# A change to a kernel

A Trainium2 kernel in raw Bass. Each change is traced through the code before it is run; then its result is given, and at the end why.

## The inputs

From the reference program:

~~~python
D_MODEL = 1024
BATCH = 1
SEQ = 256
DEPTH = 2
CHUNK = 64
N_A_LAYERS = DEPTH // 2
N_B_LAYERS = DEPTH - N_A_LAYERS
N_DENSE_LAYERS = (DEPTH + 1) // 2
N_MOE_LAYERS = DEPTH // 2
A_HEADS = 8
A_HEAD_DIM = D_MODEL // A_HEADS
A_WIDTH = A_HEADS * A_HEAD_DIM
A_CONV = 4
A_IN_COLS = 4 * A_WIDTH + 2 * A_HEADS
B_Q_HEADS = 16
B_KV_HEADS = 4
B_HEAD_DIM = 64
B_GROUP = B_Q_HEADS // B_KV_HEADS
WINDOW = 128
WINDOW_CHUNKS = WINDOW // CHUNK
BAND = (WINDOW_CHUNKS + 1) * CHUNK
REL_BUCKETS = 32
REL_MAX_DIST = 128
D_FF = 2816
N_EXPERTS = 8
TOP_K = 2
D_FF_EXPERT = 3584
MOE_BLOCK = 256
EPS = 1e-6
kernel_name = "hybrid_yoco_deltanet_swa_sink_moe"
_drawn_inputs = setup_inputs
def setup_inputs(seed: int = 0) -> dict:
    key = jax.random.key(seed)
    ks = iter(jax.random.split(key, 32))
    f32 = jnp.float32
    def nrm(shape, scale):
        return jax.random.normal(next(ks), shape, f32) * scale
    def gain(shape):
        return 1.0 + nrm(shape, 0.02)
    dt = jnp.exp(jax.random.uniform(next(ks), (N_A_LAYERS, A_HEADS), f32,
                                    math.log(1e-3), math.log(1e-1)))
    return {
        "x": nrm((BATCH, SEQ, D_MODEL), 1.0),
        "attn_norm_w": gain((DEPTH, D_MODEL)),
        "ffn_norm_w": gain((DEPTH, D_MODEL)),
        "a_w_in": nrm((N_A_LAYERS, D_MODEL, A_IN_COLS), D_MODEL ** -0.5),
        "a_conv_w": nrm((N_A_LAYERS, A_CONV, 3 * A_WIDTH), A_CONV ** -0.5),
        "a_a_log": jnp.log(jax.random.uniform(next(ks), (N_A_LAYERS, A_HEADS), f32, 1.0, 16.0)),
        "a_dt_bias": dt + jnp.log(-jnp.expm1(-dt)),
        "a_onorm_w": gain((N_A_LAYERS, A_HEAD_DIM)),
        "a_w_out": nrm((N_A_LAYERS, A_WIDTH, D_MODEL), A_WIDTH ** -0.5),
        "kv_norm_w": gain((D_MODEL,)),
        "w_kv": nrm((D_MODEL, 2 * B_KV_HEADS * B_HEAD_DIM), D_MODEL ** -0.5),
        "b_w_q": nrm((N_B_LAYERS, D_MODEL, B_Q_HEADS * B_HEAD_DIM), D_MODEL ** -0.5),
        "b_sinks": nrm((N_B_LAYERS, B_Q_HEADS), 0.5),
        "b_w_o": nrm((N_B_LAYERS, B_Q_HEADS * B_HEAD_DIM, D_MODEL), (B_Q_HEADS * B_HEAD_DIM) ** -0.5),
        "rel_bias": nrm((REL_BUCKETS, B_Q_HEADS), 0.5),
        "ffn_w_gate": nrm((N_DENSE_LAYERS, D_MODEL, D_FF), D_MODEL ** -0.5),
        "ffn_w_up": nrm((N_DENSE_LAYERS, D_MODEL, D_FF), D_MODEL ** -0.5),
        "ffn_w_down": nrm((N_DENSE_LAYERS, D_FF, D_MODEL), D_FF ** -0.5),
        "moe_router": nrm((N_MOE_LAYERS, D_MODEL, N_EXPERTS), D_MODEL ** -0.5),
        "moe_w_gate": nrm((N_MOE_LAYERS, N_EXPERTS, D_MODEL, D_FF_EXPERT), D_MODEL ** -0.5),
        "moe_w_up": nrm((N_MOE_LAYERS, N_EXPERTS, D_MODEL, D_FF_EXPERT), D_MODEL ** -0.5),
        "moe_w_down": nrm((N_MOE_LAYERS, N_EXPERTS, D_FF_EXPERT, D_MODEL), D_FF_EXPERT ** -0.5),
        "final_norm_w": gain((D_MODEL,)),
    }
def setup_inputs(seed=0):
    import zlib
    import numpy as np
    out = dict(_drawn_inputs(seed))
    spreads = {}
    factors = {'kv_norm_w': 4.477, 'b_sinks': 40.213, 'final_norm_w': 7.971}
    for name, (base, spread) in spreads.items():
        noise = np.random.default_rng([zlib.crc32(name.encode()), seed]).standard_normal(out[name].shape)
        drawn = base * np.exp(spread * noise) if base else spread * noise
        out[name] = __import__('jax').numpy.asarray(drawn.astype(out[name].dtype))
    for name, factor in factors.items():
        out[name] = (out[name] * factor).astype(out[name].dtype)
    return out
~~~

## The kernel

This version passes the check below. Parts that the changes do not touch are left out, as marked.

~~~python
import math
from contextlib import ExitStack
import numpy as np
import concourse.bass as bass
from concourse import mybir
F32 = mybir.dt.float32
F32R = mybir.dt.float32r
I32 = mybir.dt.int32
U32 = mybir.dt.uint32
ALU = mybir.AluOpType
ACT = mybir.ActivationFunctionType
AX = mybir.AxisListType
P = 128
T, D = 256, 1024
NT, KT = T // P, D // P
C = 64
NC = T // C
# ... lines 18 to 25 left out
FF, FS = 2816, 256
E, TOPK = 8, 2
FE, ES = 3584, 512
NF, NE = FF // FS, FE // ES
BLOCK = 128
OVER = TOPK * T // (BLOCK + 1)
ITEMS = E + OVER
EPS = 1e-6
LEVELS = 6
def bucket_table():
    rel = np.arange(RELS) - (2 * C + C - 1)
    nb = BUCKETS // 2
    exact = nb // 2
    dist = np.abs(rel)
    far = np.maximum(dist, 1).astype(np.float32)
    large = exact + (np.log(far / np.float32(exact)) / np.float32(math.log(MAX_DIST / exact))
                     * np.float32(nb - exact)).astype(np.int32)
    large = np.minimum(large, nb - 1)
    return np.where(rel > 0, nb, 0) + np.where(dist < exact, dist, large)
def constants():
    parts, at, off = [], {}, 0
    def add(name, a):
        nonlocal off
        full = np.zeros((P, a.shape[1]), np.float32)
        full[:a.shape[0]] = a
        at[name] = (off, a.shape[1])
        off += a.shape[1]
        parts.append(full)
    r = np.arange(P)
    same = (r[:, None] // C) == (r[None, :] // C)
# ... lines 56 to 61 stand in the diff
    add("upto", same & (r[:, None] <= r[None, :]))
    add("chunk_ones", same)
    for par in range(2):
        add(f"chunk{par}", np.broadcast_to(r[:, None] // C == par, (P, P)))
# ... lines 66 to 68 left out
    add("iota", np.broadcast_to(r[None, :], (P, P)))
# ... lines 70 to 75 left out
    hot = np.zeros((BUCKETS, RELS + 1))
    hot[bucket_table(), np.arange(RELS)] = 1.0
    add("bucket_hot", hot)
    return np.ascontiguousarray(np.concatenate(parts, axis=1).astype(np.float32)), at
class Chain:
    def __init__(self, eng, sem):
        self.eng, self.sem, self.base, self.n = eng, sem, 0, 0
# ... lines 83 to 92 left out
def trunk(nc, ins, consts, cat, out):
    ctx = ExitStack()
    with ctx:
        def sb(name, shape, dt=F32):
            return ctx.enter_context(nc.sbuf_tensor(name, shape, dt))
        def sem(name):
            return ctx.enter_context(nc.semaphore(name))
        slot0 = -(-nc.sbuf_base // 64) * 64
        slot_space = sb("slot_space", [P, 3 * KT * 512 + 16])
        slot = [nc.alloc_sbuf_tensor_at(f"weights{k}", [P, KT * 512], F32, offset=slot0 + 4 * k * KT * 512)
                for k in range(3)]
        h = sb("h", [P, NT, D])
        xt0 = -(-nc.sbuf_base // 64) * 64
        xt_space = sb("xt_space", [P, KT * T + 16])
        xt = nc.alloc_sbuf_tensor_at("xt", [P, KT, T], F32, offset=xt0)
        xn0 = -(-nc.sbuf_base // 64) * 64
        xn_space = sb("xn_space", [P, NT * D + 16])
        xn = nc.alloc_sbuf_tensor_at("xn", [P, NT, D], F32, offset=xn0)
        rows = [sb(f"norm_row{k}", [P, D]) for k in range(2)]
        cst = sb("cst", [P, consts.shape[1]])
        sm = sb("sm", [P, 832])
        router = sb("router", [P, KT, E])
        e_item = sb("e_item", [1, ITEMS + 1], I32)
        n_item = sb("n_item", [1, 1], I32)
        top_idx = sb("top_idx", [P, NT, 8], U32)
        ws0 = -(-nc.sbuf_base // 64) * 64
        ws = nc.alloc_sbuf_tensor_at("ws", [P, 28672], F32, offset=ws0)
        def rounded(name, words, at):
            return nc.alloc_sbuf_tensor_at(name, [P, words], F32R, offset=at)
        whi = [rounded(f"weights_hi{k}", 4096, ws0 + 4 * o_) for k, o_ in enumerate((20480, 16384, 8192))]
        wlo = [rounded(f"weights_lo{k}", 4096, ws0 + 4 * o_) for k, o_ in enumerate((24576, 12288, 4096))]
# ... lines 124 to 126 left out
        x0h = rounded("qkv_x_hi", KT * T, ws0 + 4 * 24064)
        x0l = rounded("qkv_x_lo", KT * T, xn0)
        hTh = rounded("hidden_hi", 512, ws0 + 4 * 1024)
        hTl = rounded("hidden_lo", 512, ws0 + 4 * 1536)
        xth = rounded("x_hi", KT * T, xt0)
        xtl = rounded("x_lo", KT * T, ws0 + 4 * 2048)
# ... lines 133 to 138 stand in the diff
            return cst[:, o:o + n]
        def view(t, off, *dims):
            n = 1
            for d in dims:
                n *= d
            v = t[:, off:off + n]
            if len(dims) == 2:
                return v.rearrange("p (a b) -> p a b", b=dims[1])
            if len(dims) == 3:
                return v.rearrange("p (a b c) -> p a b c", b=dims[1], c=dims[2])
            return v
# ... lines 150 to 154 left out
        d4 = [view(s, 0, 4, D) for s in slot]
        kq = view(ws, 0, 2, H, T)
        vT = view(ws, 4096, H, T)
        conv = view(ws, 6144, 2, T)
        sq = view(ws, 6656, 2, H, T)
# ... lines 160 to 178 left out
        S = view(ws, 27136, H, DH)
# ... lines 180 to 185 left out
        qT2 = view(ws, 2048, PAIRS, T)
        kT2 = view(ws, 4096, KVH, T)
        kN = view(ws, 14336, 2, T)
        vS = view(ws, 5120, NT, T)
        biasR = view(ws, 6144, PAIRS, BAND)
        bias = view(ws, 7680, PAIRS, BAND)
        sc = [view(ws, 9216 + 2048 * k, PAIRS, T) for k in range(2)]
        pT = [view(ws, 13312 + 512 * k, 4, P) for k in range(2)]
        Pm = view(ws, 2048, NT, P)
# ... lines 195 to 200 stand in the diff
        alog = view(sm, 120, 8)
        dtb = view(sm, 128, 8)
        beta = view(sm, 136, NT, 8)
# ... lines 204 to 208 left out
        kbs = view(sm, 280, NU)
        ssq = view(sm, 712, 2, NU)
        rkq = view(sm, 744, 2, NU)
# ... lines 212 to 217 stand in the diff
        sink = view(sm, 344, PAIRS)
        mxa = view(sm, 352, PAIRS)
        den = view(sm, 368, PAIRS)
# ... lines 221 to 229 left out
        wgt = view(sm, 492, NT, 8)
        pos = view(sm, 508, NT, 8)
# ... lines 232 to 236 left out
        ei = view(sm, 566, ITEMS + 1)
        posi = view(sm, 600, NT, ITEMS + 1)
        wi = view(sm, 640, NT, ITEMS + 2)
        posc = view(sm, 690, NT)
# ... lines 241 to 248 left out
        s_ss, s_rstd, s_xn, s_tp = sem("s_ss"), sem("s_rstd"), sem("s_xn"), sem("s_tp")
# ... lines 250 to 252 left out
        s_h = sem("s_h")
# ... lines 254 to 280 left out
            sem(n) for n in ("s_sc", "s_scb", "s_sub", "s_exp", "s_esk", "s_p", "s_pt", "s_pTc", "s_pv", "s_oT2"))
        s_aw = sem("s_aw")
        s_router, s_log, s_gd, s_ge, s_selr, s_posmm, s_items = (
# ... lines 284 to 289 stand in the diff
        s_out = sem("s_out")
        s_first, s_first_f = sem("s_first"), sem("s_first_f")
        PRE = [3, 3, 3]
# ... lines 293 to 302 left out
        moe = Mlp(m_g, m_u, m_t, m_d, m_act, m_hid, m_hT, m_hTl, NF, KT * ES)
# ... lines 304 to 309 left out
        def _(sp):
            sp.dma_start(h[:, :, :], ins["x"][0].rearrange("(t p) d -> p t d", p=P)).then_inc(s_x, 16)
            def load(k, dst, src, free=None, count=0):
                if free is not None:
                    sp.wait_ge(free, count)
                sp.dma_start(dst, src).then_inc(loaded[k], 16)
            sp.wait_ge(s_const, 16)
# ... lines 317 to 326 left out
            df = view(slot[2], 0, 2, D)
            def ffn_gu(k, w, s, free, count):
                load(k, gf[k], w[:, bass.ds(s * FS, FS)].rearrange("(k p) n -> p k n", p=P), free, count)
            def ffn_d(s, free, count):
                load(2, df, wd[bass.ds(s * FS, FS), :].rearrange("(k p) n -> p k n", p=P), free, count)
            ffn_gu(1, wu, 0, s_gate_mm, 4)
            sp.dma_start(first_gate, cols(wg, 0, FS)).then_inc(s_first_f, 16)
# ... lines 334 to 336 left out
            with sp.Fori(2, NF) as s:
# ... lines 338 to 345 left out
            sp.wait_ge(f_g, NF)
            sp.dma_start(view(first_chunk, 0, KT, ES), cols(mg[0], 0, ES)).then_inc(s_first, 16)
            load(0, g8[0], cols(ins["b_w_o"][0], 0, 512), s_vmm2, 1)
            load(1, g8[1], cols(ins["b_w_o"][0], 512, 512), s_qmm, 2)
# ... lines 350 to 355 stand in the diff
            def e_load(i, e, e1, last):
                def gu(k, w, x, f, s):
                    load(k, g8[k], w[bass.ds(x, 1), :, bass.ds(f * ES, ES)].rearrange("e (k p) n -> p (e k) n", p=P),
                         w_lo[k], s * 2 + 2 * NF)
                def dn(f, s):
                    load(2, d4[2],
                         md[bass.ds(e, 1), bass.ds(f * ES, ES), :].rearrange("e (k p) n -> p (e k) n", p=P),
                         w_lo[2], s * 2 + 2 * NF)
                with sp.Fori(2, NE) as f:
                    gu(0, mg, e, f, i * NE + f)
                    gu(1, mu, e, f, i * NE + f)
                    dn(f - 1, i * NE + (f - 1))
                if not last:
                    gu(0, mg, e1, 0, i * NE + NE)
                    gu(1, mu, e1, 0, i * NE + NE)
                dn(NE - 1, i * NE + (NE - 1))
                if not last:
                    gu(0, mg, e1, 1, i * NE + (NE + 1))
                    gu(1, mu, e1, 1, i * NE + (NE + 1))
                    load(2, d4[2],
                         md[bass.ds(e1, 1), 0:ES, :].rearrange("e (k p) n -> p (e k) n", p=P),
                         w_lo[2], i * (2 * NE) + (2 * NE + 2 * NF))
            with sp.Fori(0, n_more) as i:
                e = sp.value_load(e_item[0:1, bass.ds(i, 1)], min_val=0, max_val=E - 1)
                e1 = sp.value_load(e_item[0:1, bass.ds(i + 1, 1)], min_val=0, max_val=E - 1)
                e_load(i, e, e1, False)
            e = sp.value_load(e_item[0:1, bass.ds(n_more, 1)], min_val=0, max_val=E - 1)
            e_load(n_more, e, e, True)
            for t in range(NT):
                sp.wait_ge(s_xn, 2 * 5 + t + 1)
                sp.dma_start(out[0, t * P:(t + 1) * P, :], xn[:, t, :]).then_inc(s_out, 16)
            sp.wait_ge(s_out, 16 * NT)
        @block.gpsimd
        def _(pool):
# ... lines 390 to 398 left out
            half2 = K("minus_half")
            def norm_rstd(k):
                for t in range(NT):
                    pool.wait_ge(s_ss, 2 * k + t + 1)
                    rstd(rs[:, k, t:t + 1], ss[:, k, t:t + 1], half2[:, 0:1], s_rstd, 1.0 / D)
# ... lines 404 to 406 left out
            for c in range(1, 6):
                pool.wait_ge(q_hi, 2 * c)
                w_ = slice(2048, 4096)
                pool.tensor_tensor(qlo[c % 3][:, w_], slot[c % 3][:, w_], qhi[(c + 1) % 2][:, w_].bitcast(F32),
                                   ALU.subtract).then_inc(q_lop, 1)
# ... lines 412 to 415 left out
            pool.tensor_tensor(dbeta, many(K("eye64"), NU), wide(brk, C), ALU.mult).then_inc(s_dbeta, 1)
            pool.wait_ge(s_rkq, 1)
            pool.tensor_tensor(drq, many(K("eye64"), NU), wide(rkq[:, 1, :], C), ALU.mult).then_inc(s_dbeta, 1)
# ... lines 419 to 421 left out
            xg = xn[:, :, :].rearrange("p t (h d) -> p (t h) d", d=DH)
# ... lines 423 to 427 left out
            for k in range(1, 5):
                norm_rstd(k)
                if k == 1:
                    pool.wait_ge(s_browc, 1)
                    pool.dma_start(bias_rows.ap(), view(ws, 18432, RELS + 1)[0:QH, :]).then_inc(s_bdram, 16)
                    pool.wait_ge(s_bdram, 16)
                    for hp in range(2):
# ... lines 435 to 440 stand in the diff
            link = Chain(act, ach)
            names = [ins["attn_norm_w"][0:1, :], ins["ffn_norm_w"][0:1, :], None,
                     ins["attn_norm_w"][1:2, :], ins["ffn_norm_w"][1:2, :], None]
            names[2] = ins["kv_norm_w"].rearrange("(a n) -> a n", a=1)
            names[5] = ins["final_norm_w"].rearrange("(a n) -> a n", a=1)
            def row_load(k):
                if k >= 2:
                    act.wait_ge(s_xn, 2 * (k - 2) + 2)
                act.dma_start(rows[k % 2][:, :], names[k].to_broadcast([P, D])).then_inc(s_row[k % 2], 16)
            def squares(k, h_done=None, base=0, tiles=range(NT)):
                for t in tiles:
                    if h_done is not None:
# ... lines 453 to 456 left out
            def turned(k, groups=range(4)):
                if k not in NATIVE:
                    for g in groups:
                        t, q = divmod(g, 2)
                        act.wait_ge(s_tp, 4 * k + g + 1)
                        act.activation(view(xth, 0, KT, T)[:, 4 * q:4 * q + 4, t * P:(t + 1) * P],
                                       bank[6 + q][:, :].rearrange("p (a b) -> p a b", b=P),
                                       ACT.Copy).then_inc(s_xth, 1)
                    return
                for g in (0, 2):
                    act.wait_ge(s_tp, 4 * k + g + 1)
                    act.activation(xt[:, 0:4, (g // 2) * P:(g // 2 + 1) * P],
                                   bank[6][:, :].rearrange("p (a b) -> p a b", b=P), ACT.Copy).then_inc(s_xta, 1)
            xt_junk = view(ws, 0, D)
# ... lines 471 to 474 left out
            act.dma_start(wtail, w_in[0][:, 4 * D:4 * D + 16].rearrange("(k p) n -> p k n", p=P)).then_inc(s_tlin, 16)
# ... lines 476 to 480 left out
            for t in range(NT):
                act.wait_ge(s_xta, t + 1)
                act.wait_ge(s_xtv, t + 1)
                act.activation(view(x0h, 0, KT, T)[:, :, t * P:(t + 1) * P], xt[:, :, t * P:(t + 1) * P],
                               ACT.Copy).then_inc(s_x0h, 1)
            def q_round(c):
# ... lines 487 to 489 left out
                for j in range(2):
                    w_ = slice(2048 * j, 2048 * j + 2048)
                    act.activation(qhi[(c + 1) % 2][:, w_], slot[c % 3][:, w_], ACT.Copy).then_inc(q_hi, 1)
# ... lines 493 to 502 left out
            act.activation(beta, tail[:, :, 0:8], ACT.Exp, scale=-1.0).then_inc(s_bexp, 1)
# ... lines 504 to 507 left out
            act.activation(nx, nx, ACT.Ln, bias=K("one")).then_inc(s_soft, 1)
# ... lines 509 to 528 left out
            for lv in range(1, LEVELS):
                for g in range(2):
                    n = 2 * lv + g
                    act.wait_ge(s_X, n + 1)
                    act.activation(xs[:, g * 8:(g + 1) * 8, :], bank[g][:, :].rearrange("p (a b) -> p a b", b=C),
                                   ACT.Copy).then_inc(s_xs, 1)
            for g in range(2):
                act.wait_ge(s_wmm, g + 1)
                for par in range(2):
                    act.activation(wT[:, 8 * g:8 * g + 8, par, :], bank[2 + par][:, :].rearrange("p (a b) -> p a b", b=C),
                                   ACT.Copy).then_inc(s_w, 1)
# ... lines 540 to 552 left out
            for g in range(4):
                act.wait_ge(s_otp, g + 1)
                act.activation(xt[:, 4 * (g % 2):4 * (g % 2) + 4, (g // 2) * P:(g // 2 + 1) * P],
                               bank[(5, 7, 0, 1)[g]][:, :].rearrange("p (a b) -> p a b", b=P),
                               ACT.Copy).then_inc(s_ot, 1)
            def w_round(m, k, s, freed=None, count=0):
# ... lines 559 to 563 left out
                for j in range(2):
                    act.activation(whi[k][:, j * n:(j + 1) * n], slot[k][:, j * n:(j + 1) * n],
                                   ACT.Copy).then_inc(w_hi[k], 1)
            w_round(ffn, 1, 0)
            act.wait_ge(s_first_f, 16)
            for j in range(2):
                act.activation(view(whi[0], 1024 * j, 4, FS), first_gate[:, 4 * j:4 * j + 4, :],
                               ACT.Copy).then_inc(w_hi[0], 1)
# ... lines 572 to 581 left out
            def hid_round(m, s):
                act.wait_ge(m.t, s + 1)
                act.activation(hTh[:, :], bank[2][:, :], ACT.Copy).then_inc(m.hT, 1)
            def rounds(m, s, extra=None, more=True, down=True):
                silu(m, s)
                hid_round(m, s - 1)
                if more:
                    w_round(m, 0, s + 1, m.g, s + 1)
                    w_round(m, 1, s + 1, m.u, s + 1)
                if extra is not None:
                    extra()
                if down:
                    w_round(m, 2, s, m.d, s)
# ... lines 595 to 603 left out
            squares(2, s_h, 4)
# ... lines 605 to 607 left out
            act.activation(kN.rearrange("p a b -> p (a b)"), bank[0][:, :], ACT.Copy).then_inc(s_kT, 1)
            kT4 = kT2.rearrange("p (j par) t -> p j par t", par=2)
            own, other = (view(bank[b], 0, 2, T) for b in (0, 1))
            for par in range(2):
                act.activation(kT4[par * C:par * C + C, :, par, :], own[par * C:par * C + C, :, :], ACT.Copy)
            act.wait_ge(s_kmm, 2)
            for par in range(2):
                a = act.activation(kT4[C - par * C:P - par * C, :, par, :], other[C - par * C:P - par * C, :, :],
                                   ACT.Copy)
# ... lines 617 to 620 left out
            for g in range(4):
                act.wait_ge(s_qmm, g + 1)
                act.activation(qT2[:, 2 * g:2 * g + 2, :], bank[3 + g % 2][:, :].rearrange("p (a b) -> p a b", b=T),
                               ACT.Copy, scale=HD ** -0.5).then_inc(s_qT, 1)
# ... lines 625 to 630 left out
            for n in range(NC):
                for g in range(PAIRS // 2):
# ... lines 633 to 640 left out
                    if nk == 1 or w == P:
                        act.activation(dst[0:w, 0:2 * nk, :], src[0:w, 0:2 * nk, :], ACT.Copy).then_inc(s_pTc, 2)
                    else:
                        act.activation(dst[:, 0:2, :], src[:, 0:2, :], ACT.Copy).then_inc(s_pTc, 1)
                        act.activation(dst[0:w, 2:4, :], src[0:w, 2:4, :], ACT.Copy).then_inc(s_pTc, 1)
            act.wait_ge(s_first, 16)
            for j in range(2):
                w_ = slice(2048 * j, 2048 * j + 2048)
                act.activation(whi[0][:, w_], first_chunk[:, w_], ACT.Copy).then_inc(w_hi[0], 1)
            squares(4, s_h, 8)
            turned(4)
            w_round(moe, 1, 0)
            act.wait_ge(s_gd, 1)
            act.activation(gt[:, :, 1], gt[:, :, 1], ACT.Exp).then_inc(s_ge, 1)
            def gathered(n):
# ... lines 656 to 671 stand in the diff
                if not last:
                    rounds(moe, s0 + NE, extra=lambda: out_half(i))
            gathered(0)
            silu(moe, 0, True)
            w_round(moe, 0, 1, m_g, 1)
            w_round(moe, 1, 1, m_u, 1)
            w_round(moe, 2, 0)
            act.wait_ge(s_items, 1)
            n_more = act.value_load(n_item[0:1, 0:1], min_val=E - 1, max_val=ITEMS - 1)
            with act.Fori(0, n_more) as i:
                e_pass(i, False)
# ... lines 683 to 690 stand in the diff
            link = Chain(dve, vch)
            def norm_x(k, t):
                if t == 0:
                    dve.wait_ge(s_row[k % 2], 16 * (k // 2 + 1))
                dve.wait_ge(s_rstd, 2 * k + t + 1)
                dve.scalar_tensor_tensor(out=xn[:, t, :], in0=h[:, t, :], scalar=rs[:, k, t:t + 1],
                                         in1=rows[k % 2][:, :], op0=ALU.mult, op1=ALU.mult).then_inc(s_xn, 1)
# ... lines 698 to 710 left out
            def convolve(ct):
# ... lines 712 to 715 left out
                link(dve.tensor_scalar(dst, src[:, 0:T], cw[:, 72 + ct:73 + ct], None, ALU.mult))
                for sh in range(1, CONV):
                    w = (CONV - 1 - sh) * 24 + ct
                    i_ = dve.scalar_tensor_tensor(out=dst[:, sh:T], in0=src[:, 0:T - sh], scalar=cw[:, w:w + 1],
                                                  in1=dst[:, sh:T], op0=ALU.mult, op1=ALU.add)
# ... lines 721 to 724 left out
                if ct == 0:
                    for t in range(NT):
                        dve.wait_ge(s_x0h, t + 1)
                        v = lambda x: view(x, 0, KT, T)[:, :, t * P:(t + 1) * P]
                        dve.tensor_tensor(v(x0l), xt[:, :, t * P:(t + 1) * P], v(x0h).bitcast(F32),
                                          ALU.subtract).then_inc(s_x0l, 1)
                if ct % 4 == 0 and ct < 20:
                    c = ct // 4 + 1
                    dve.wait_ge(q_hi, 2 * c - 1)
                    dve.tensor_tensor(qlo[c % 3][:, 0:2048], slot[c % 3][:, 0:2048],
                                      qhi[(c + 1) % 2][:, 0:2048].bitcast(F32), ALU.subtract).then_inc(q_lo, 1)
# ... lines 736 to 755 left out
            dve.tensor_tensor(lgtri, many(K("tri"), NU), wide(lgf, C), ALU.mult).then_inc(s_lgtri, 1)
# ... lines 757 to 802 left out
            for lv in range(LEVELS):
                for g in range(2):
# ... lines 805 to 807 left out
                    dve.tensor_tensor(um[:, us, :], U[:, us, :], many(K(f"level{lv}"), 8), ALU.mult).then_inc(s_um, 1)
                if lv == 0:
                    dve.wait_ge(s_um, 2)
                for g in range(2):
                    us = slice(8 * g, 8 * g + 8)
                    if lv == 0:
                        link(dve.tensor_tensor(tT[:, us, :], eye, um[:, us, :], ALU.subtract))
                        dve.wait_ge(s_X, g + 1)
                        dve.tensor_tensor(tm[:, us, :], eye, bank[g][:, :].rearrange("p (a b) -> p a b", b=C),
                                          ALU.subtract).then_inc(s_T, 1)
                    else:
# ... lines 819 to 824 left out
                        dve.tensor_tensor(t_, t_, half_cols(bank[[4, 6][g]][:, :].rearrange("p (a b) -> p a b", b=C),
                                                            lv, 1), ALU.subtract).then_inc(s_T, 1)
# ... lines 827 to 842 left out
            for n in range(NC):
# ... lines 844 to 848 left out
                for q in range(2):
                    dve.tensor_tensor(vnew[r, 4 * q:4 * q + 4, :], u[r, t * H + 4 * q:t * H + 4 * q + 4, :],
                                      bank[q][r, :].rearrange("p (a b) -> p a b", b=DH), ALU.subtract).then_inc(s_v, 1)
# ... lines 852 to 876 left out
            def add_h(t, sem_in, base, banks, first):
                for q in range(2):
                    dve.wait_ge(sem_in, base + 2 * t + q + 1)
                    hs = h[:, t, q * 512:q * 512 + 512]
                    dve.tensor_tensor(hs, hs, bank[banks[2 * t + q]][:, :], ALU.add).then_inc(s_h, 1)
                dve.wait_ge(s_h, first + 2 * t + 2)
            def w_rest(m, k, s):
                n = m.cols // 2
                for j in range(2):
                    dve.wait_ge(w_hi[k], s * 2 + (2 * m.first + j + 1))
                    c = slice(j * n, j * n + n)
                    dve.tensor_tensor(wlo[k][:, c], slot[k][:, c], whi[k][:, c].bitcast(F32),
                                      ALU.subtract).then_inc(w_lo[k], 1)
            def x_rest(t):
                for q in range(2):
                    dve.wait_ge(s_xth, 2 * t + q + 1)
                    v = lambda x: view(x, 0, KT, T)[:, 4 * q:4 * q + 4, t * P:(t + 1) * P]
                    dve.tensor_tensor(v(xtl), bank[6 + q][:, :].rearrange("p (a b) -> p a b", b=P),
                                      v(xth).bitcast(F32), ALU.subtract).then_inc(s_xtl, 1)
            w_rest(ffn, 1, 0)
            for j in range(2):
                dve.wait_ge(w_hi[0], j + 1)
                dve.tensor_tensor(view(wlo[0], 1024 * j, 4, FS), first_gate[:, 4 * j:4 * j + 4, :],
                                  view(whi[0], 1024 * j, 4, FS).bitcast(F32), ALU.subtract).then_inc(w_lo[0], 1)
# ... lines 901 to 912 left out
            def hid_rest(m, s):
                dve.wait_ge(m.hT, s + 1)
                dve.tensor_tensor(hTl[:, :], bank[2][:, :], hTh[:, :].bitcast(F32), ALU.subtract).then_inc(m.hTl, 1)
            def rests(m, s, extra=None, more=True, down=True):
                hid_rest(m, s - 1)
                if more:
                    w_rest(m, 0, s + 1)
                hidden(m, s)
                if more:
                    w_rest(m, 1, s + 1)
                if extra is not None:
                    extra()
                if down:
                    w_rest(m, 2, s)
# ... lines 927 to 932 left out
            rests(ffn, NF - 1, more=False, down=False)
# ... lines 934 to 954 left out
            for n in range(NC):
# ... lines 956 to 973 left out
                link(dve.tensor_tensor(esk, sink, mxa, ALU.subtract))
                dve.tensor_tensor(s_[:, :, k0:k1], s_[:, :, k0:k1], wide(mxa, L), ALU.subtract).then_inc(s_sub, 1)
# ... lines 976 to 983 left out
            heads_out(NC - 1)
            link(dve.memset(ei, 0.0))
            link(dve.memset(posi, -1.0))
# ... lines 987 to 994 stand in the diff
                dve.tensor_tensor(wlo[0][:, w_], first_chunk[:, w_], whi[0][:, w_].bitcast(F32),
                                  ALU.subtract).then_inc(w_lo[0], 1)
            for t in range(NT):
# ... lines 998 to 1000 left out
            w_rest(moe, 1, 0)
# ... lines 1002 to 1007 left out
            dve.tensor_tensor(gt[:, :, 1], top8[:, :, 1], top8[:, :, 0], ALU.subtract).then_inc(s_gd, 1)
# ... lines 1009 to 1012 left out
            io8 = many(K("iota")[:, 0:8], NT)
# ... lines 1014 to 1018 left out
            link(dve.tensor_tensor(wgt, oh1, oh2, ALU.add))
            dve.wait_ge(s_posmm, 1)
            link(dve.scalar_tensor_tensor(out=pos, in0=view(bank[4], 0, NT, 8), scalar=1.0, in1=sel,
                                          op0=ALU.add, op1=ALU.mult))
# ... lines 1023 to 1032 stand in the diff
                    c = slice(q * 512, (q + 1) * 512)
                    dve.tensor_tensor(xel[:, c], bank[5 + q][:, :], xeh[:, c].bitcast(F32),
# ... lines 1035 to 1064 stand in the diff
            for k in range(1, 8):
                link(dve.tensor_tensor(rank[:, k:k + 1], rank[:, k - 1:k], over[:, k - 1:k], ALU.add))
            link(dve.tensor_copy(ei[:, 0:8], K("iota")[:, 0:8]))
            link(dve.tensor_copy(posi[:, :, 0:8], pos))
            link(dve.tensor_copy(wi[:, :, 1:9], wgt))
            for k in range(OVER):
                link(dve.tensor_scalar(ohk, rank, float(k), None, ALU.is_equal))
                link(dve.tensor_tensor(ohk, ohk, over, ALU.mult))
                link(dve.tensor_tensor(cntx, ohk, K("iota")[:, 0:8], ALU.mult))
                link(dve.tensor_reduce(ei[:, 8 + k:9 + k], cntx, AX.X, ALU.add))
                link(dve.tensor_tensor(tmp8, pos, many(ohk, NT), ALU.mult))
                link(dve.tensor_reduce(posi[:, :, 8 + k], tmp8, AX.X, ALU.add))
                link(dve.tensor_tensor(tmp8, wgt, many(ohk, NT), ALU.mult))
                link(dve.tensor_reduce(wi[:, :, 9 + k], tmp8, AX.X, ALU.add))
            link(dve.tensor_scalar(posi[:, :, 8:8 + OVER], posi[:, :, 8:8 + OVER], float(-BLOCK), None, ALU.add))
            link(dve.tensor_copy(e_item[0:1, :], ei[0:1, :]))
            link(dve.tensor_scalar(nover, nover, float(E - 1), None, ALU.add))
            dve.tensor_copy(n_item[0:1, :], nover[0:1, :]).then_inc(s_items, 1)
            dve.wait_ge(s_items, 1)
            n_more = dve.value_load(n_item[0:1, 0:1], min_val=E - 1, max_val=ITEMS - 1)
            w_rest(moe, 0, 1)
            hidden(moe, 0, True)
            w_rest(moe, 1, 1)
            w_rest(moe, 2, 0)
            with dve.Fori(0, n_more) as i:
                link.loop(i, 2)
                e_pass(i, False)
            link.end(n_more)
# ... lines 1093 to 1102 stand in the diff
            ident = K("ident")
            def turn(k, tiles=range(NT)):
                for t in tiles:
                    pe.wait_ge(s_xn, 2 * k + t + 1)
                    for q in range(2):
# ... lines 1108 to 1111 left out
                        for j in range(4):
                            kt = 4 * q + j
                            m = pe.transpose(bank[6 + q][:, j * P:(j + 1) * P], xn[:, t, kt * P:(kt + 1) * P], ident)
# ... lines 1115 to 1125 left out
            pe.transpose(bank[7][:, 0:96], convrow[0:96, :], ident[0:96, 0:96]).then_inc(s_cwt, 1)
            tail = view(bank[5], 0, NT, 16)
            pe.wait_ge(s_tlin, 16)
            for t in range(NT):
                for kt in range(KT):
                    m = pe.matmul(tail[:, t, :], xt[:, kt, t * P:(t + 1) * P], wtail[:, kt, :],
                                  start=kt == 0, stop=kt == KT - 1)
# ... lines 1133 to 1137 left out
            def qkv(c):
# ... lines 1139 to 1144 left out
                for j in range(4):
# ... lines 1146 to 1149 left out
                    for kt in range(KT):
                        dst, first, last = bank[ct % 2][:, 0:T], kt == 0, kt == KT - 1
                        if c:
                            wh, wl = view(qhi[(c + 1) % 2], 0, KT, 512), view(qlo[c % 3], 0, KT, 512)
                            m = product(dst, wh[:, kt, col], wl[:, kt, col], view(x0h, 0, KT, T)[:, kt, :],
                                        view(x0l, 0, KT, T)[:, kt, :], first, last)
# ... lines 1156 to 1325 left out
            def project(t, slots, counts, banks, done, halves=range(2)):
                for q in halves:
                    pe.wait_ge(loaded[slots[q]], 16 * counts[q])
# ... lines 1329 to 1353 left out
            def f_proj(k, s, done, free):
                pe.wait_ge(w_lo[k], s * 2 + 2)
                pe.wait_ge(free, s)
# ... lines 1357 to 1382 left out
            pe.wait_ge(s_h, 4)
# ... lines 1384 to 1454 left out
            def values(n):
# ... lines 1456 to 1460 left out
                for g in range(4):
# ... lines 1462 to 1464 left out
                    for kk in range(nk):
                        rows_ = w if kk == nk - 1 else P
                        for j in range(2):
                            m = pe.transpose(bank[6 + m_ % 2][0:rows_, (2 * kk + j) * P:(2 * kk + j + 1) * P],
                                             sc[n % 2][:, 2 * g + j, kk * P:kk * P + rows_], ident)
# ... lines 1470 to 1500 left out
            for t in range(NT):
                for kt in range(KT):
                    m = pe.matmul(bank[3][:, t * E:(t + 1) * E], xt[:, kt, t * P:(t + 1) * P], router[:, kt, :],
                                  start=kt == 0, stop=kt == KT - 1)
            m.then_inc(s_log, 1)
            pe.wait_ge(s_selr, 1)
            pe.matmul(bank[4][:, 0:8], K("before"), sel[:, 0, :], start=True, stop=True)
            pe.matmul(bank[4][:, 8:16], K("ones"), sel[:, 0, :], start=True, stop=False)
# ... lines 1509 to 1515 stand in the diff
                        for t in range(NT):
# ... lines 1517 to 1533 stand in the diff
            eh, el = view(xeh, 0, KT, P), view(xel, 0, KT, P)
            def e_proj(k, s, done, free=None):
                if free is not None:
                    pe.wait_ge(free, s)
                wh, wl = view(whi[k], 0, KT, ES), view(wlo[k], 0, KT, ES)
                for kt in range(KT):
                    if kt % 4 == 0:
                        pe.wait_ge(w_lo[k], s * 2 + (2 * NF + kt // 4 + 1))
                    m = product(bank[k][:, :], eh[:, kt, :], el[:, kt, :], wh[:, kt, :], wl[:, kt, :],
                                kt == 0, kt == KT - 1)
                m.then_inc(done, 1)
            def e_turn(s):
                pe.wait_ge(m_hid, s + 1)
                for j in range(4):
                    m = pe.transpose(bank[2][:, j * P:(j + 1) * P], hid[:, j * P:(j + 1) * P], ident)
                m.then_inc(m_t, 1)
            def e_down(s, start, stop):
                pe.wait_ge(m_hTl, s + 1)
                wh, wl = view(whi[2], 0, 4, D), view(wlo[2], 0, 4, D)
# ... lines 1553 to 1560 left out
            def e_step(s, between=None, start=False, stop=False):
                e_proj(0, s, m_g, m_act)
                e_turn(s - 1)
                e_proj(1, s, m_u, m_hid)
                if between is not None:
                    between()
                e_down(s - 1, start, stop)
# ... lines 1568 to 1585 stand in the diff
                else:
# ... lines 1587 to 1593 stand in the diff
            pe.wait_ge(s_items, 1)
            n_more = pe.value_load(n_item[0:1, 0:1], min_val=E - 1, max_val=ITEMS - 1)
            with pe.Fori(0, n_more) as i:
# ... lines 1597 to 1603 stand in the diff
    nc = bacc.Bacc("TRN2", target_bir_lowering=False, num_devices=1)
    arrays, aps = {}, {}
    for n, a in inputs.items():
        a = np.ascontiguousarray(a)
        arrays["in_" + n] = a
        aps[n] = nc.dram_tensor("in_" + n, a.shape, mybir.dt.from_np(a.dtype), kind="ExternalInput").ap()
    table, at = constants()
    arrays["in_consts"] = table
    consts = nc.dram_tensor("in_consts", table.shape, F32, kind="ExternalInput").ap()
    out = nc.dram_tensor("out", (1, T, D), F32, kind="ExternalOutput").ap()
    trunk(nc, aps, consts, at, out)
    return run(nc, [arrays], core_ids=[0]).results[0]["out"]
~~~

## The check

Each version is built for the chip and then run in the instruction-level simulator with its race detector on. The run must end, and the outputs must be finite and agree with the reference within bounds. A version can fail by a data race, a semaphore race, a deadlock, NaN or inf, wrong values, a read of memory that it has not written, or a refusal by the build. The simulator fills memory that was never written with NaN and refuses most reads of bytes that still belong to an earlier tile.

## Change 1, to the kernel above

~~~diff
--- before.py
+++ after.py
@@ -56,6 +56,8 @@
     j, i = (r % C)[:, None], np.arange(C)[None, :]
     add("ident", np.eye(P))
     add("one", np.ones((P, 1)))
+    add("token", r[:, None] + np.array([[-T, P - T]]))
+    add("spare_row", T + r[:, None])
     add("minus_half", np.full((P, 2 * NU), -0.5))
     add("ones", np.ones((P, P)))
     add("later", same & (r[:, None] > r[None, :]))
@@ -133,6 +135,9 @@
         xeh = rounded("expert_x_hi", KT * P, xt0)
         xel = rounded("expert_x_lo", KT * P, xt0 + 4 * KT * P)
         bank = [ctx.enter_context(nc.psum_tensor(f"bank{k}", [P, 512], F32)) for k in range(8)]
+        slot_row = [sb(f"slot_row{k}", [P, 1], U32) for k in range(2)]
+        xn_rows = nc.dram_tensor("xn_rows", (T + P, D), F32, kind="Internal").ap()
+        h_rows = nc.dram_tensor("h_rows", (T + P, D), F32, kind="Internal").ap()
         bias_rows = nc.dram_tensor("bias_rows", (QH, RELS + 1), F32, kind="Internal")
         def K(name):
             o, n = cat[name]
@@ -195,6 +200,8 @@
         PT = view(ws, 2304, T)
         ye = view(ws, 2560, D)
         sel = view(ws, 3584, NT, E)
+        slot_rhs = view(ws, 3600, NT, 2)
+        xg_e = xn[:, 0, :]
         ss = view(sm, 0, 6, NT)
         rs = view(sm, 12, 6, NT)
         cw = view(sm, 24, CONV * 24)
@@ -212,6 +219,7 @@
         brk = view(sm, 776, NU)
         kds = view(sm, 792, NU)
         egq = view(sm, 808, NU)
+        w_next, w_now = view(sm, 824, 1), view(sm, 825, 1)
         sso = view(sm, 296, NU)
         rso = view(sm, 312, NU)
         sinkrow = view(sm, 328, QH)
@@ -284,6 +292,9 @@
             sem(n) for n in ("s_router", "s_log", "s_gd", "s_ge", "s_selr", "s_posmm", "s_items"))
         m_P, m_gath, m_X, m_Pt, m_PT = (sem(n) for n in ("m_P", "m_gath", "m_X", "m_Pt", "m_PT"))
         m_Xl = sem("m_Xl")
+        s_rows, m_slot, m_next, m_now = (sem(n) for n in ("s_rows", "m_slot", "m_next", "m_now"))
+        s_hback = sem("s_hback")
+        m_rows, m_added, m_turn = (sem(n) for n in ("m_rows", "m_added", "m_turn"))
         m_g, m_u, m_t, m_d = (sem(n) for n in ("m_g", "m_u", "m_t", "m_d"))
         m_hTl = sem("m_hTl")
         m_act, m_hid, m_hT, m_y, m_sc, m_h = (sem(n) for n in ("m_act", "m_hid", "m_hT", "m_y", "m_sc", "m_h"))
@@ -350,6 +361,14 @@
             load(2, d4[2], md[0][0:ES, :].rearrange("(k p) n -> p k n", p=P), s_qmm, 4)
             load(0, g8[0], cols(mg[0], ES, ES), s_aw, 3)
             load(1, g8[1], cols(mu[0], 0, ES), s_aw, 4)
+            for t in range(NT):
+                sp.wait_ge(s_h, 8 + 2 * t + 2)
+                sp.dma_start(h_rows[t * P:(t + 1) * P, :], h[:, t, :]).then_inc(s_rows, 16)
+            sp.dma_start(h_rows[T:T + P, :], h[:, 0, :]).then_inc(s_rows, 16)
+            for t in range(NT):
+                sp.wait_ge(s_xn, 2 * 4 + t + 1)
+                sp.dma_start(xn_rows[t * P:(t + 1) * P, :], xn[:, t, :]).then_inc(s_rows, 16)
+            sp.dma_start(xn_rows[T:T + P, :], xn[:, 0, :]).then_inc(s_rows, 16)
             load(1, g8[1], cols(mu[0], ES, ES), w_lo[1], 2 * NF + 2)
             sp.wait_ge(s_items, 1)
             n_more = sp.value_load(n_item[0:1, 0:1], min_val=E - 1, max_val=ITEMS - 1)
@@ -435,6 +454,25 @@
                         pool.dma_start(biasR[hp * C:(hp + 1) * C, :, :],
                                        bass.AP(tensor=bias_rows, offset=hp * (RELS + 1),
                                                ap=[[1, C], [2 * (RELS + 1), PAIRS], [1, BAND]])).then_inc(s_bR, 16)
+            pool.memset(w_now, 0.0).then_inc(m_added, 16)
+            pool.wait_ge(s_rows, 16 * 6)
+            pool.wait_ge(s_items, 1)
+            n_more = pool.value_load(n_item[0:1, 0:1], min_val=E - 1, max_val=ITEMS - 1)
+            with pool.Fori(0, n_more) as i:
+                pool.wait_ge(m_next, i * 2 + 4)
+                pool.sem_inc(m_turn, 1)
+                pool.indirect_dma_start(out=xg_e, out_offset=None, in_=xn_rows[:, :],
+                                        in_offset=bass.IndirectOffsetOnAxis(ap=slot_row[0][:, 0:1], axis=0),
+                                        compute_op=ALU.bypass).then_inc(m_rows, 16)
+                pool.wait_ge(m_y, i * 2 + 2)
+                pool.wait_ge(m_now, i + 1)
+                pool.sem_inc(m_turn, 1)
+                pool.indirect_dma_start(out=h_rows[:, :],
+                                        out_offset=bass.IndirectOffsetOnAxis(ap=slot_row[1][:, 0:1], axis=0),
+                                        in_=ye, in_offset=None, compute_op=ALU.add).then_inc(m_added, 16)
+            pool.wait_ge(m_added, n_more * 16 + 16)
+            pool.sem_inc(m_turn, 1)
+            pool.dma_start(h[:, :, :], h_rows[0:T, :].rearrange("(t p) d -> p t d", p=P)).then_inc(s_hback, 16)
             norm_rstd(5)
         @block.scalar
         def _(act):
@@ -656,16 +694,21 @@
                 for q in range(2):
                     act.wait_ge(m_gath, n * 2 + (q + 1))
                     act.activation(xeh[:, q * 512:(q + 1) * 512], bank[5 + q][:, :], ACT.Copy).then_inc(m_X, 1)
-            def turned_back(i):
-                act.wait_ge(m_Pt, i + 1)
+            def turned_back():
+                act.wait_ge(m_Pt, 1)
                 act.activation(PT, bank[7][:, 0:T], ACT.Copy).then_inc(m_PT, 1)
-            def out_half(i):
+            def out_half(i, last=False):
                 act.wait_ge(m_d, i * NE + NE)
-                act.activation(ye[:, 0:512], bank[3][:, :], ACT.Copy).then_inc(m_y, 1)
+                act.wait_ge(m_added, i * 16 + 16)
+                if last:
+                    act.activation(ye[:, 0:512], bank[3][:, :], ACT.Copy).then_inc(m_y, 1)
+                else:
+                    act.wait_ge(m_now, i + 1)
+                    act.activation(ye[:, 0:512], bank[3][:, :], ACT.Copy, scale=w_now).then_inc(m_y, 1)
             def e_pass(i, last):
                 s0 = i * NE
                 rounds(moe, s0 + 1)
-                rounds(moe, s0 + 2, extra=lambda: turned_back(i))
+                rounds(moe, s0 + 2, extra=turned_back if last else None)
                 with act.Fori(3, NE - 1) as f:
                     rounds(moe, s0 + f)
                 rounds(moe, s0 + (NE - 1), extra=None if last else lambda: gathered(i + 1), more=not last, down=not last)
@@ -683,8 +726,8 @@
             e_pass(n_more, True)
             hid_round(moe, n_more * NE + (NE - 1))
             w_round(moe, 2, n_more * NE + (NE - 1), m_d, n_more * NE + (NE - 1))
-            out_half(n_more)
-            act.wait_ge(m_h, n_more * 4 + 8)
+            out_half(n_more, True)
+            act.wait_ge(m_h, 4)
             squares(5)
         @block.vector
         def _(dve):
@@ -987,8 +1030,6 @@
             link(dve.memset(wi, 0.0))
             link(dve.memset(rank, 0.0))
             link(dve.memset(wcur, 0.0))
-            dve.memset(ye, 0.0).then_inc(m_y, 2)
-            dve.memset(PT, 0.0).then_inc(m_PT, 1)
             for j in range(2):
                 dve.wait_ge(w_hi[0], 2 * NF + j + 1)
                 w_ = slice(2048 * j, 2048 * j + 2048)
@@ -1023,10 +1064,25 @@
             link(dve.tensor_scalar(pos, pos, -1.0, None, ALU.add))
             for t in range(NT):
                 dve.tensor_scalar(Pm[:, t, :], K("iota"), pos[:, t, 0:1], None, ALU.is_equal).then_inc(m_P, 1)
+            dve.tensor_tensor(slot_rhs[:, :, 0], K("token"), pos[:, :, 0], ALU.subtract).then_inc(m_P, 1)
+            dve.tensor_copy(slot_rhs[:, :, 1], wgt[:, :, 0]).then_inc(m_P, 1)
             def one_hot(n):
+                dve.wait_ge(m_slot, n)
                 link(dve.tensor_copy(posc, posi[:, :, bass.ds(n, 1)].rearrange("p a b -> p (a b)")))
                 for t in range(NT):
                     dve.tensor_scalar(Pm[:, t, :], K("iota"), posc[:, t:t + 1], None, ALU.is_equal).then_inc(m_P, 1)
+                dve.tensor_tensor(slot_rhs[:, :, 0], K("token"), posc, ALU.subtract).then_inc(m_P, 1)
+                dve.tensor_copy(slot_rhs[:, :, 1:2], wi[:, :, bass.ds(n + 1, 1)]).then_inc(m_P, 1)
+            def slots(n):
+                dve.wait_ge(m_slot, n + 1)
+                dve.tensor_tensor(slot_row[0][:, 0:1], bank[7][:, 0:1], K("spare_row"), ALU.add).then_inc(m_next, 1)
+                dve.tensor_copy(w_next, bank[7][:, 1:2]).then_inc(m_next, 1)
+            def advance(i):
+                dve.wait_ge(m_added, i * 16 + 16)
+                dve.wait_ge(m_next, i * 2 + 2)
+                link(dve.tensor_copy(slot_row[1][:, 0:1], slot_row[0][:, 0:1]))
+                dve.tensor_copy(w_now, w_next).then_inc(m_now, 1)
+                dve.wait_ge(m_now, i + 1)
             def gathered(n):
                 for q in range(2):
                     dve.wait_ge(m_X, n * 2 + (q + 1))
@@ -1035,30 +1091,35 @@
                                       ALU.subtract).then_inc(m_Xl, 1)
             def scattered(n, half_):
                 if half_ == 0:
+                    dve.wait_ge(s_hback, 16)
                     link(dve.tensor_copy(wcur, wi[:, :, bass.ds(n, 1)].rearrange("p a b -> p (a b)")))
                 for t in range(NT):
                     q = 2 * half_ + t
-                    dve.wait_ge(m_sc, n * 4 + (q + 1))
+                    dve.wait_ge(m_sc, q + 1)
                     hs = h[:, t, half_ * 512:half_ * 512 + 512]
                     dve.scalar_tensor_tensor(out=hs, in0=bank[5 + q % 2][:, :], scalar=wcur[:, t:t + 1], in1=hs,
                                              op0=ALU.mult, op1=ALU.add).then_inc(m_h, 1)
-            def out_half(i):
+            def out_half(i, last=False):
                 dve.wait_ge(m_d, i * NE + NE)
-                dve.tensor_copy(ye[:, 512:D], bank[4][:, :]).then_inc(m_y, 1)
+                if last:
+                    dve.wait_ge(m_added, i * 16 + 16)
+                    dve.tensor_copy(ye[:, 512:D], bank[4][:, :]).then_inc(m_y, 1)
+                else:
+                    dve.tensor_scalar(ye[:, 512:D], bank[4][:, :], w_now, None, ALU.mult).then_inc(m_y, 1)
             def e_pass(i, last):
                 s0 = i * NE
                 def second():
-                    scattered(i, 1)
-                    dve.wait_ge(m_Pt, i + 1)
-                    one_hot(i + 1)
-                rests(moe, s0 + 1, extra=lambda: scattered(i, 0))
-                rests(moe, s0 + 2, extra=second)
+                    advance(i)
+                    slots(i + 1)
+                rests(moe, s0 + 1, extra=None if last else lambda: one_hot(i + 1))
+                rests(moe, s0 + 2, extra=None if last else second)
                 with dve.Fori(3, NE - 1) as f:
                     rests(moe, s0 + f)
                 rests(moe, s0 + (NE - 1), extra=None if last else lambda: gathered(i + 1), more=not last, down=not last)
                 if not last:
                     rests(moe, s0 + NE, extra=lambda: out_half(i))
             gathered(0)
+            slots(0)
             link(dve.tensor_copy(cnt, bank[4][:, 16:24]))
             link(dve.tensor_scalar(over, cnt, float(BLOCK), None, ALU.is_gt))
             link(dve.tensor_reduce(nover, over, AX.X, ALU.add))
@@ -1093,10 +1154,10 @@
             e_pass(n_more, True)
             hid_rest(moe, n_more * NE + (NE - 1))
             w_rest(moe, 2, n_more * NE + (NE - 1))
-            out_half(n_more)
+            out_half(n_more, True)
             for half_ in range(2):
                 scattered(n_more + 1, half_)
-            dve.wait_ge(m_h, n_more * 4 + 8)
+            dve.wait_ge(m_h, 4)
             norm_xn(5)
         @block.tensor
         def _(pe):
@@ -1509,7 +1570,7 @@
             pe.matmul(bank[4][:, 8:16], K("before"), sel[:, 1, :], start=False, stop=True)
             pe.matmul(bank[4][:, 16:24], K("ones"), sel[:, 0, :], start=True, stop=False)
             pe.matmul(bank[4][:, 16:24], K("ones"), sel[:, 1, :], start=False, stop=True).then_inc(s_posmm, 1)
-            def gather(n):
+            def first_gather():
                 for q in range(2):
                     for j in range(4):
                         kt = 4 * q + j
@@ -1517,17 +1578,32 @@
                             m = pe.matmul(bank[5 + q][:, j * P:(j + 1) * P], xn[:, t, kt * P:(kt + 1) * P],
                                           Pm[:, t, :], start=t == 0, stop=t == NT - 1)
                     m.then_inc(m_gath, 1)
-            def scatter(n, half_):
+            def slots(n, free=None):
+                pe.wait_ge(m_P, n * 4 + 4)
+                if free is not None:
+                    pe.wait_ge(m_next, free)
+                for t in range(NT):
+                    m = pe.matmul(bank[7][:, 0:2], Pm[:, t, :], slot_rhs[:, t, :], start=t == 0, stop=t == NT - 1)
+                m.then_inc(m_slot, 1)
+            def turn_rows(i):
+                pe.wait_ge(m_rows, i * 16 + 16)
+                for q in range(2):
+                    for j in range(4):
+                        kt = 4 * q + j
+                        m = pe.transpose(bank[5 + q][:, j * P:(j + 1) * P], xg_e[:, kt * P:(kt + 1) * P], ident)
+                    m.then_inc(m_gath, 1)
+            def scatter(i, half_):
                 if half_ == 0:
-                    pe.wait_ge(m_PT, n + 1)
-                    pe.wait_ge(m_y, n * 2 + 2)
+                    pe.wait_ge(m_PT, 1)
+                    pe.wait_ge(m_y, i * 2 + 2)
                 for t in range(NT):
                     q = 2 * half_ + t
                     if half_:
-                        pe.wait_ge(m_h, n * 4 + (q - 1))
+                        pe.wait_ge(m_h, q - 1)
                     pe.matmul(bank[5 + q % 2][:, :], PT[:, t * P:(t + 1) * P], ye[:, half_ * 512:(half_ + 1) * 512],
                               start=True, stop=True).then_inc(m_sc, 1)
             def turn_back(i):
+                pe.wait_ge(m_next, i * 2 + 2)
                 for t in range(NT):
                     m = pe.transpose(bank[7][:, t * P:(t + 1) * P], Pm[:, t, :], ident)
                 m.then_inc(m_Pt, 1)
@@ -1568,18 +1644,15 @@
             def e_pass(i, last):
                 s0 = i * NE
                 def second():
-                    scatter(i, 1)
-                    turn_back(i)
-                def ahead():
-                    for t in range(NT):
-                        pe.wait_ge(m_P, i * 2 + (NT + t + 1))
-                    pe.wait_ge(m_h, i * 4 + 4)
-                    gather(i + 1)
-                e_step(s0 + 1, lambda: scatter(i, 0), start=True)
+                    if last:
+                        turn_back(i)
+                    else:
+                        slots(i + 1, i * 2 + 2)
+                e_step(s0 + 1, start=True)
                 e_step(s0 + 2, second)
                 with pe.Fori(3, NE - 1) as f:
                     e_step(s0 + f)
-                e_step(s0 + (NE - 1), None if last else ahead)
+                e_step(s0 + (NE - 1), None if last else lambda: turn_rows(i))
                 if last:
                     e_turn(s0 + (NE - 1))
                     e_down(s0 + (NE - 1), False, True)
@@ -1587,7 +1660,8 @@
                     pe.wait_ge(m_Xl, i * 2 + 4)
                     e_step(s0 + NE, stop=True)
             pe.wait_ge(m_P, 2)
-            gather(0)
+            first_gather()
+            slots(0)
             pe.wait_ge(m_Xl, 2)
             e_proj(0, 0, m_g)
             e_proj(1, 0, m_u)
@@ -1597,7 +1671,7 @@
                 e_pass(i, False)
             e_pass(n_more, True)
             for half_ in range(2):
-                scatter(n_more + 1, half_)
+                scatter(n_more, half_)
 def kernel(**inputs):
     import concourse.bacc as bacc
     from concourse.bass_utils import run_bass_kernel_spmd as run
~~~

### Trace

**Step 1. The hunks.**
- Constants: `token` (two columns, r-256 and r-128) and `spare_row` (256+r).
- Allocation: `slot_row[0..1]` U32 [P,1]; DRAM `xn_rows`, `h_rows` of 384 rows.
- Views: `slot_rhs` at ws 3600..3603, `xg_e` = `xn[:, 0, :]`, `w_next` and `w_now` at sm 824 and 825.
- Semaphores: `s_rows`, `m_slot`, `m_next`, `m_now`, `s_hback`, `m_rows`, `m_added`, `m_turn`.
- SP: six copies to DRAM.
- Pool: `memset`, a loop of gather and add-scatter, then the read-back of `h`.
- ACT: `turned_back` only in the last pass; `out_half` scaled by `w_now`.
- DVE: initial memsets of `ye` and `PT` removed; `slots`, `advance` added; `scattered` only at the end.
- PE: `first_gather`, `slots` on bank 7, `turn_rows` on banks 5/6, one final `scatter`.

**Step 2. Slot arithmetic.** For a token in slot j, the matmul gives tok-256-j; adding `spare_row` = 256+j gives tok. An empty slot gives 0+256+j, a spare row. All 128 indices are distinct and below 384, so the Trainium skill's DMA rule on repeated scatter indices is met. Unselected tokens have pos -1 and a zero row in `Pm`. An overflow item has `posi` = pos-128, so the same cancellation holds. Integers this small are exact in fp32. Weight column: `wi[:, :, n+1]` belongs to item n, since `wi[:, :, 1:9]` receives `wgt`; the final `scattered(n_more + 1, ...)` uses the same offset. Empty slots get weight 0.

**Step 3. Initialised rows.** `h_rows[T:T+P]` and `xn_rows[T:T+P]` are filled from tile 0. `s_rows` receives 2+1+2+1 = 6 increments of 16, and Pool waits for 96. Gathered spare rows are finite and end multiplied by 0. The SP waits are s_h 10 and 12 and s_xn 9 and 10, produced from weights loaded earlier, so the queue moves on.

**Step 4. Views.** `sel` ends at 3600, `ye` at 3584; `slot_rhs` fits between them and 4096. `egq` covers 808..823 with NU=16; `sm` has 832 words. `x_lo` also covers 2048..4095, but `sel` already lies there at this point in the kernel.

**Step 5. m_P and m_slot.** Initially `m_P` is 2+2 = 4, and each `one_hot` adds 4. `slots(n)` waits n*4+4: 4, 8, 12. `one_hot(1)` waits `m_slot` >= 1, so PE has finished reading `Pm` and `slot_rhs`. PE `slots(i+1, i*2+2)` waits for DVE's two reads of bank 7. Pass 0: 2; pass 1: 4; `turn_back(n_more)` waits 2*n_more+2, reached after pass n_more-1. Each count is available.

**Step 6. slot_row lifetimes.** `advance(i)` copies row 0 to row 1 under `link`, which orders it before `slots(i+1)` overwrites row 0. Pool gather i waits `m_next` >= 2i+4. Row 0 is next overwritten in pass i+1, after DVE passed `gathered(i+1)`, which needs ACT's `m_X`, PE's `m_gath` and `m_rows` >= 16i+16. Row 1 is rewritten by `advance(i+1)` after `m_added` >= 16i+32, the completion of scatter i.

**Step 7. xg_e.** Does the first gather overwrite `xn[:, 0, :]` too early? `m_next` >= 4 implies `slots(1)` on PE, after `first_gather`; matmuls complete in order. The SP reads end with `s_rows` 96. Gather i+1 waits for `slots(i+2)`, which PE issues after `turn_rows(i)`.

**Step 8. ye and w_now.** ACT writes `ye` after `m_added` >= 16i+16: 16 from the memset for i=0, then scatter i-1. DVE has the same wait in `advance(i)`. Can ACT's `m_y` for i+1 stand in for DVE's for i? ACT first needs scatter i, which needed `m_y` >= 2i+2, so it cannot. `w_now` is rewritten only after scatter i, hence after both scaled copies.

**Step 9. The removed waits.** `scatter(i, 0)` waited `m_y` just before `e_down(s0, start=True)` overwrote banks 3/4. Is that gap open now? `e_down` waits `m_hTl` >= s0+1. DVE raises it in `hid_rest(s0)`, after its own `out_half(i-1)`, and after `m.hT` >= s0+1, which ACT raises after its `out_half(i-1)`. The Trainium skill states these queues are strict FIFO, and both bank readers precede those increments. The old `m_h` wait guarded banks 5/6 against scatters that no longer run in the loop; `m_Xl` covers the remaining reads.

**Step 10. Chain count.** `link.loop(i, 2)` assumes two linked instructions per trip. Before: one in `one_hot`, one in `scattered`. Now: one in `one_hot`, one in `advance`. The count stays two.

**Step 11. A middle trip for deadlock.** DVE `slots(i+1)` waits on PE's `second`, which follows `e_proj(1, ...)` and needs only `m_P` from `rests(s0+1)` and an old `m_next`. Pool's scatter i-1 needs `m_y` 2i, given at the end of the previous pass. `turn_rows(i)` comes at the last step but one of the pass. No cycle appears.

**Step 12. The end.** `m_sc` and `m_h` now count 1..4; PE waits `m_h` 1 and 2 before reusing banks 5 and 6. `m_PT` and `m_Pt` are 1. `h` is read back after `m_added` 16*n_more+16, and `scattered` waits `s_hback` 16. The last item is unscaled in `ye` and scaled by `wcur`. The sum has every item once.

**Step 13. Operands.** `memset` raises `m_added` by 16, although the Trainium skill advises a dedicated DMA semaphore that is 0 at first use. By count, this fixed offset of 16 is consistent in every wait. The skill allows a [P,1] scale pointer in ACTIVATE, and an accumulating DMA from GpSimd. DVE reads at most one PSUM input in each new instruction.

**Step 14. Placement of slot_row.** `ws` is placed with `alloc_sbuf_tensor_at`, and no printed line reserves its space as `xt_space` does for `xt`. `sb("slot_row...")` comes later. Could it fall at the start of `ws`, where `xt_junk` lies? If the fixed allocation does not move `sbuf_base`, only the alignment gap before `ws0` protects 8 bytes. Lines 124 to 126 and much of the constant table are left out, so the gap cannot be formed. This stays open and would appear as a data race.

**Step 15. Weighing.** Every traced handshake closes, including the removed bank wait. The riskiest new access is the gather into `xn[:, 0, :]`, closed by `pool.wait_ge(m_next, i * 2 + 4)` and `pool.wait_ge(s_rows, 16 * 6)`. The unresolved placement of `slot_row` is the main reservation. The forecast is a pass.

Verdict before the run: it passes the check (chance of passing: 66 in 100).

### Result

The version failed with a data race.

~~~text
RaceCondition: Single-core race (core 0)
WRITE(ws_54) without proper synchronization with prior op WRITE(slot_row0) which is DVE instruction #449, but this WRITE is only synchronized with DVE instructions through #448.
Prior Instruction I-2066 : DVE TensorTensor wait:S[m_slot]>=1 out=[dt.uint32@slot_row0_set:[[1, 128], [1, 1]]] in=[dt.float32@bank7_set:[[512, 128], [1, 1]], dt.float32@cst_set+131:[[2276, 128], [1, 1]]] op=AluOpType.add  update:S[m_next]++1
Current Instruction I-895 : ACT Activation wait:S[m_g]>=1 out=[dt.float32@ws_54_set:[[28672, 128], [1, 512]]] in=[dt.float32@bank0_set:[[512, 128], [1, 512]], 0, 1, 0] func=ActivationFunctionType.Silu  update:S[m_act]++1
~~~

## Trying a fix

Step 14 left this open: `slot_row0`, allocated after `ws` was placed at `ws0`, shares its bytes, so ACT's Silu write to `ws` (I-895) races with DVE's `slots(0)` write (I-2066). Both `slot_row` tensors must be allocated before `ws0` is read from `nc.sbuf_base`.

~~~diff
--- before.py
+++ after.py
@@ -118,4 +118,5 @@
         n_item = sb("n_item", [1, 1], I32)
         top_idx = sb("top_idx", [P, NT, 8], U32)
+        slot_row = [sb(f"slot_row{k}", [P, 1], U32) for k in range(2)]
         ws0 = -(-nc.sbuf_base // 64) * 64
         ws = nc.alloc_sbuf_tensor_at("ws", [P, 28672], F32, offset=ws0)
@@ -136,5 +137,4 @@
         xel = rounded("expert_x_lo", KT * P, xt0 + 4 * KT * P)
         bank = [ctx.enter_context(nc.psum_tensor(f"bank{k}", [P, 512], F32)) for k in range(8)]
-        slot_row = [sb(f"slot_row{k}", [P, 1], U32) for k in range(2)]
         xn_rows = nc.dram_tensor("xn_rows", (T + P, D), F32, kind="Internal").ap()
         h_rows = nc.dram_tensor("h_rows", (T + P, D), F32, kind="Internal").ap()
~~~

With `slot_row` below `ws0`, no view of `ws` can share its bytes. Offsets inside `ws` stay relative to `ws0`. The printed tensors and `ws` total about 209,700 bytes per partition, under 208 KiB, so a small shift likely fits. The run stopped before the first gather, so a fault in the Pool loop or in a left-out view near `sm` 824 may still be hidden; the traced handshakes make a pass likelier. Chance of passing: 72 in 100.

The patched version stopped with an error in the simulator.

~~~text
RuntimeError: Attempt to update semaphore #238 m_added in software dma but it must start at 0 and instead its value is 16
~~~

### A second try, on top of the first

The race on `slot_row0` no longer shows; a second fault that it hid does. `pool.memset(w_now, 0.0).then_inc(m_added, 16)` leaves `m_added` at 16 before the first add-scatter of the Pool loop, a software DMA, updates it. The message demands 0 at that point, the rule that step 13 names and passes over by count. The memset's value is never used: `advance(0)` writes `w_now` and raises `m_now` before ACT or DVE reads it. Its only use is the offset of 16. A repair has to drop the memset and take 16 from each of the four waits: ACT `out_half`, DVE `advance`, DVE `out_half` in the last pass, and Pool's wait before the read-back. Raising another semaphore instead would keep a write that nobody reads.

~~~diff
--- before.py
+++ after.py
@@ -455,5 +455,4 @@
                                        bass.AP(tensor=bias_rows, offset=hp * (RELS + 1),
                                                ap=[[1, C], [2 * (RELS + 1), PAIRS], [1, BAND]])).then_inc(s_bR, 16)
-            pool.memset(w_now, 0.0).then_inc(m_added, 16)
             pool.wait_ge(s_rows, 16 * 6)
             pool.wait_ge(s_items, 1)
@@ -471,5 +470,5 @@
                                         out_offset=bass.IndirectOffsetOnAxis(ap=slot_row[1][:, 0:1], axis=0),
                                         in_=ye, in_offset=None, compute_op=ALU.add).then_inc(m_added, 16)
-            pool.wait_ge(m_added, n_more * 16 + 16)
+            pool.wait_ge(m_added, n_more * 16)
             pool.sem_inc(m_turn, 1)
             pool.dma_start(h[:, :, :], h_rows[0:T, :].rearrange("(t p) d -> p t d", p=P)).then_inc(s_hback, 16)
@@ -700,5 +699,5 @@
             def out_half(i, last=False):
                 act.wait_ge(m_d, i * NE + NE)
-                act.wait_ge(m_added, i * 16 + 16)
+                act.wait_ge(m_added, i * 16)
                 if last:
                     act.activation(ye[:, 0:512], bank[3][:, :], ACT.Copy).then_inc(m_y, 1)
@@ -1079,5 +1078,5 @@
                 dve.tensor_copy(w_next, bank[7][:, 1:2]).then_inc(m_next, 1)
             def advance(i):
-                dve.wait_ge(m_added, i * 16 + 16)
+                dve.wait_ge(m_added, i * 16)
                 dve.wait_ge(m_next, i * 2 + 2)
                 link(dve.tensor_copy(slot_row[1][:, 0:1], slot_row[0][:, 0:1]))
@@ -1103,5 +1102,5 @@
                 dve.wait_ge(m_d, i * NE + NE)
                 if last:
-                    dve.wait_ge(m_added, i * 16 + 16)
+                    dve.wait_ge(m_added, i * 16)
                     dve.tensor_copy(ye[:, 512:D], bank[4][:, :]).then_inc(m_y, 1)
                 else:
~~~

`m_added` is now 0 at the first scatter and 16 times the number of finished scatters afterwards. Pass 0 waits for 0 and pass i for scatter i-1; the read-back waits for all `n_more`. Scatter i is issued only after `m_y` reaches 2i+2, hence after both engines' waits of pass i, so its increments cannot race with them. The add-scatter, later trips and the read-back have not been seen to run, so a third fault remains possible. Chance of passing: 77 in 100.

The patched version passed the check.

The last run confirms both repairs together: no race on `slot_row0`, no refusal over `m_added`, and outputs within the bounds. It cures the faults: `slot_row` has its own bytes, and only the add-scatters raise `m_added`. Neither repair was the only one possible: a reservation over the bytes of `ws`, as `xt_space` gives `xt`, would also have kept `slot_row` apart, and a semaphore of its own for the `memset` would also have left `m_added` at 0. Only the unread initial `memset` of `w_now` is given up; the gather and add-scatter stay. The second patch's five hunks were not run singly, and the patched version was not run on a chip.

## Why change 1 failed

Two rules decide. From code and message: one range of bytes under two names needs an ordering or separate space. From the second message and the rule that step 13 names: a semaphore that a software DMA updates is dedicated and 0 at its first use there, which consistent counts do not replace. Before the change, no printed `sb` allocation followed `ws`, and `m_added` did not exist.

A chip would be harmed by the overlap too (not run): Silu values can replace row numbers before `advance(0)` copies them and the indirect DMA uses them, or row numbers can replace hidden values. Ordering the two reported writes alone would not help. No run shows what a chip would do with `m_added` at 16 before the first scatter; the simulator refused it.

The trace in hindsight. Step 14 found the place but left the question open, and step 15 still forecast a pass.

The code answered more than step 14 allowed. The `slot_space`, `xt_space` and `xn_space` reservations make sense only if a fixed placement leaves `sbuf_base` alone. A gap below 64 bytes was then the only protection. If the allocator pads each tensor to 32 bytes (likely, not stated for `sb`), the gap is 0 or 32 bytes and the two `slot_row` tensors take 64, so at least `slot_row1` falls in `ws`, whatever the width of `cst`.

Step 6 checked `slot_row` only against accesses by that name, assuming it had its own bytes.

Step 13 quoted the semaphore rule and then accepted `pool.memset(w_now, 0.0).then_inc(m_added, 16)` by count. The run after the first repair refused exactly that.

To carry over. When a change adds an `sb` allocation after a tensor placed at a fixed offset from `nc.sbuf_base`, check that a reservation covers the fixed tensor's bytes; if none does, trace the new buffer against every access to the old one. When it adds a semaphore that a software DMA updates, check that only software DMAs raise it and that it is 0 at the first one, however well the counts agree.
